# A change to a kernel

A Trainium2 kernel in raw Bass. Each change is traced through the code before it is run; then its result is given, and at the end why.

## The inputs

From the reference program:

~~~python
D_MODEL = 1024
BATCH = 1
SEQ = 256
DEPTH = 2
DEC_BATCH = 8
DEC_SEQ = 8
PAST_LEN = 1024
PAGE_SIZE = 128
N_A_LAYERS = DEPTH // 2
N_B_LAYERS = DEPTH - N_A_LAYERS
POOL_WINDOWS = (2, 4, 8, 16)
N_POOL_GROUPS = len(POOL_WINDOWS)
POOL_GROUP_DIM = D_MODEL // N_POOL_GROUPS
POOL_STATE = max(POOL_WINDOWS) - 1
N_HEADS = 16
HEAD_DIM = D_MODEL // N_HEADS
N_KV_HEADS = 4
HEADS_PER_KV = N_HEADS // N_KV_HEADS
CMP_BLOCK = 32
CMP_STRIDE = 16
CMP_HIDDEN = 2 * HEAD_DIM
SEL_BLOCK = 64
N_SEL = 16
WINDOW = 512
Q_BLOCK = 128
SEL_Q_BLOCK = 64
N_PAGED_SLOTS = 4
ROPE_THETA = 10000.0
SCALE = HEAD_DIM ** -0.5
N_GROUPS = 4
EXPERTS_PER_GROUP = 4
N_EXPERTS = N_GROUPS * EXPERTS_PER_GROUP
D_EXPERT = 512
TOP_K_INNER = 2
EPS = 1e-6
NEG = -1e30
TINY = 1e-30
BIG = 1e4
kernel_name = 'yoco_pool_nsa_hmoe_step'
~~~

The reference program's inputs, by name, type and shape:

~~~text
x_prompt: float32 [1, 256, 1024]
x_sample: float32 [8, 8, 1024]
state_pool: float32 [1, 8, 15, 1024]
cache_kv: float32 [80, 128, 4, 4, 64]
page_table: int32 [8, 8]
state_win: float32 [8, 512, 2, 4, 64]
norm_mix: float32 [2, 1024]
norm_ffn: float32 [2, 1024]
pool_w: float32 [1, 4, 256, 256]
pool_scale: float32 [1, 1024]
kv_norm: float32 [1024]
w_kv: float32 [1024, 1536]
k_norm: float32 [3, 64]
cmp_pe: float32 [2, 32, 64]
cmp_w1: float32 [2, 2048, 128]
cmp_b1: float32 [2, 128]
cmp_w2: float32 [2, 128, 64]
w_qg: float32 [1, 1024, 1072]
q_norm: float32 [1, 64]
w_o: float32 [1, 1024, 1024]
router_group: float32 [2, 1024, 4]
router_expert: float32 [2, 1024, 16]
w_gate_up: float32 [2, 16, 1024, 1024]
w_down: float32 [2, 16, 512, 1024]
~~~

## The kernel

This version passes the check below. Parts that the changes do not touch are left out, as marked.

~~~python
from contextlib import ExitStack, contextmanager
import concourse.bass as bass
from concourse import mybir
F32 = mybir.dt.float32
F32R = mybir.dt.float32r
I32 = mybir.dt.int32
ALU = mybir.AluOpType
ACT = mybir.ActivationFunctionType
AX = mybir.AxisListType
P = 128
D = 1024
KD = D // P
SEQ, NSEQ, STEPS = 256, 8, 8
NEWTOK = NSEQ * STEPS
TOK = SEQ + NEWTOK
TILE_ROWS = (P, P, NEWTOK)
NT = len(TILE_ROWS)
# ... lines 18 to 32 left out
NE, NG, EPG, FE = 16, 4, 4, 512
CAP = 64
SCALE = HD ** -0.5
EPS = 1e-6
NEG = -1e30
# ... lines 38 to 91 left out
class Steps:
    def __init__(self, eng, sem, base=0):
        self.eng, self.sem, self.n, self.base = eng, sem, 0, base
    def add(self, ins):
        ins.then_inc(self.sem, 1)
        self.n += 1
        self.eng.wait_ge(self.sem, self.base + self.n)
def build(nc, I, O):
    with ExitStack() as ctx:
        def sb(name, shape, dtype=F32):
            return ctx.enter_context(nc.sbuf_tensor(name, shape, dtype))
        M = {}
        M["H"] = sb("residual", [P, NT, D])
        M["C"] = sb("constants", [P, NCONST["C"]])
        M["gT"] = sb("gainsT", [P, 5, KD])
        M["stat"] = sb("row_stats", [P, 64])
# ... lines 108 to 111 left out
        M["ps"] = [ctx.enter_context(nc.psum_tensor(f"bank{i}", [P, 512], F32)) for i in range(8)]
        M["spill"] = nc.dram_tensor("ffn_input_T", [P, KD * TOK], F32, kind="Internal").ap()
# ... lines 114 to 129 left out
def region(nc, M, tag, words):
    with nc.sbuf_tensor("modelT_" + tag, [P, KD, TOK], F32) as XT, \
            nc.sbuf_tensor("arena_" + tag, [P, words], F32) as A:
# ... lines 133 to 135 left out
def new_sem(nc, M, name):
    M["sems"].append(nc.alloc_semaphore(name))
    return M["sems"][-1]
# ... lines 139 to 142 left out
def const(M, name, rows=P):
    table, at, w = CONST[name]
    return M[table][0:rows, at:at + w]
# ... lines 146 to 148 left out
        block = ctx.enter_context(nc.Block())
# ... lines 150 to 167 left out
        def _(dve):
            nc.vector.memset(M["gates"][:, :, :], 0.0)
            nc.vector.memset(M["stat"][:, :], 1.0)
def row_sums(act, scratch, stat, src, summed, rooted, scaled):
    for i, rows in enumerate(TILE_ROWS):
        act.activation(scratch[0:rows, :], src[0:rows, i, :], ACT.Square,
                       accum_out=stat[0:rows, i:i + 1]).then_inc(summed, 1)
        act.wait_ge(summed, i + 1)
    act.wait_ge(scaled, 1)
    act.activation(stat[:, 8:8 + NT], stat[:, 4:4 + NT], ACT.Sqrt).then_inc(rooted, 1)
def pool_operands(M):
    A, at = M["A"], 6 * D
    PM = A[:, at:at + NPOOL * NPM].rearrange("p (g n) -> p g n", g=NPOOL)
    at += NPOOL * NPM
    PW = A[:, at:at + NPOOL * 2 * GD].rearrange("p (g k n) -> p g k n", g=NPOOL, k=2)
    return A[:, 0:D], A[:, D:2 * D], A[:, 5 * D:6 * D], PM, PW
def pool_mixer(nc, I, O, M):
    A, H, XT, ps = M["A"], M["H"], M["XT"], M["ps"]
    gain, pscale, SP, PM, PW = pool_operands(M)
    XN = A[:, 2 * D:5 * D].rearrange("p (i n) -> p i n", i=NT)
    at = 6 * D + NPOOL * NPM + NPOOL * 2 * GD
    scratch = A[:, at:at + D]
    prod = A[:, at + D:at + 2 * D]
    stat = M["stat"]
    S = STATE * NSEQ
    with ExitStack() as ctx:
        sem = lambda n: new_sem(nc, M, n)
        rows_in, mats_in = M["pool_rows_in"], M["pool_mats_in"]
        summed, scaled, rooted = sem("pool_summed"), sem("pool_scaled"), sem("pool_rooted")
        chain, xn_ready = sem("pool_chain"), sem("pool_xn_ready")
        mixed, mix_copied = sem("pool_mixed"), sem("pool_mix_copied")
        projected, added, stored = sem("pool_projected"), sem("pool_added"), sem("pool_stored")
        block = ctx.enter_context(nc.Block())
        @block.sync
        def _(sp):
            sp.dma_start(O["new_pool_sample"][0, :, 0:STATE - STEPS, :],
                         I["state_pool"][0, :, STEPS:STATE, :]).then_inc(stored, 16)
            for n in range(RING):
                load_unit(sp, I, M, 0, n)
            sp.wait_ge(xn_ready, NT)
            sp.dma_start(O["new_pool_prompt"][0, 0], XN[P - STATE:P, 1, :]).then_inc(stored, 16)
            for b in range(NSEQ):
                sp.dma_start(O["new_pool_sample"][0, b, STATE - STEPS:STATE, :],
                             XN[b * STEPS:(b + 1) * STEPS, 2, :]).then_inc(stored, 16)
            sp.wait_ge(stored, 16 * (2 + NSEQ))
        @block.scalar
        def _(act):
            row_sums(act, scratch, stat, H, summed, rooted, scaled)
            for c in range(KD):
                act.wait_ge(mixed, c + 1)
                nc.scalar.copy(XT[:, c, :], ps[c % 2][:, 0:TOK]).then_inc(mix_copied, 1)
        @block.vector
        def _(dve):
# ... lines 221 to 226 left out
            for i, rows in enumerate(TILE_ROWS):
                for half in range(2):
                    dve.wait_ge(projected, 2 * i + half + 1)
                    cols = slice(half * 512, half * 512 + 512)
# ... lines 231 to 261 left out
def row_rstd(nc, dve, st, stat, summed, scaled, rooted, width):
    dve.wait_ge(summed, NT)
    nc.vector.tensor_scalar(stat[:, 4:4 + NT], stat[:, 0:NT], 1.0 / width, EPS, ALU.mult, ALU.add)\
        .then_inc(scaled, 1)
    dve.wait_ge(rooted, 1)
    st.add(nc.vector.reciprocal(stat[:, 12:12 + NT], stat[:, 8:8 + NT]))
def norm_transpose(nc, I, M, tag, targets):
    H, ps, stat, gT = M["H"], M["ps"], M["stat"], M["gT"]
    Z = M["A"][:, 31248:31248 + NT * D].rearrange("p (i n) -> p i n", i=NT)
    scratch = M["A"][:, 31248 + NT * D:31248 + (NT + 1) * D]
    ident = const(M, "ident")
    with ExitStack() as ctx:
        sem = lambda n: new_sem(nc, M, tag + n)
        summed, scaled, rooted, chain = sem("_summed"), sem("_scaled"), sem("_rooted"), sem("_chain")
        z_ready, turned, copied = sem("_z_ready"), sem("_turned"), sem("_copied")
        consts_in = sem("_constants_landed")
        block = ctx.enter_context(nc.Block())
        @block.sync
        def _(sp):
            sp.dma_start(M["CA"][:, :], I["attention_consts"]).then_inc(consts_in, 16)
            load_projections(sp, I, M)
            sp.wait_ge(consts_in, 16)
        @block.scalar
        def _(act):
            row_sums(act, scratch, stat, H, summed, rooted, scaled)
# ... lines 287 to 306 left out
        def _(pe):
            n = 0
            for i, rows in enumerate(TILE_ROWS):
                pe.wait_ge(z_ready, i + 1)
                for half in range(2):
                    if n >= 4:
                        pe.wait_ge(copied, n - 3)
                    for k in range(4):
                        c = 4 * half + k
                        last = pe.transpose(ps[n % 4][:, k * rows:(k + 1) * rows],
# ... lines 317 to 455 stand in the diff
@contextmanager
def weight_ring(nc, M, layer):
    with nc.sbuf_tensor(f"weight_ring{layer}", [P, RING, 2, D], F32) as M["ring"]:
        M["unit_in"] = [new_sem(nc, M, f"ffn{layer}_unit_landed{n}") for n in range(RING)]
        M["unit_used"] = new_sem(nc, M, f"ffn{layer}_unit_used")
        yield
        del M["ring"]
def load_unit(sp, I, M, layer, n):
    pair, j = divmod(n, UNITS)
    if j < KD:
        e, at, src = 2 * pair + j // 4, 2 * P * (j % 4), I["w_gate_up"]
    else:
        e, at, src = 2 * pair + j % 2, 2 * P * ((j - KD) // 2), I["w_down"]
    sp.dma_start(M["ring"][:, n % RING], src[layer][e, at:at + 2 * P, :].rearrange("(a p) n -> p a n", p=P))\
        .then_inc(M["unit_in"][n % RING], 16)
def ffn(nc, I, M, layer):
    with ExitStack() as ctx:
        def sb(name, shape, dtype=F32):
            return ctx.enter_context(nc.sbuf_tensor(f"ffn{layer}_{name}", shape, dtype))
        R = {
            "comb": sb("weights", [P, NT, NE]), "comb_over": sb("weights_over", [P, NT, NE]),
            "combp": sb("weight_parts", [P, NT, NE, 2], F32R), "member": sb("member", [P, NT, NE]),
# ... lines 478 to 549 stand in the diff
def moe(nc, I, M, R, layer):
    H, ps, XP, RW = M["H"], M["ps"], R["xp"], M["ring"]
    ident, slots = const(M, "ident"), const(M, "slots")
    unit_in, used = M["unit_in"], M["unit_used"]
    FH = FE // 2
    NM = 2 * NT
    with ExitStack() as ctx:
        def sb(name, shape, dtype=F32):
            return ctx.enter_context(nc.sbuf_tensor(f"moe{layer}_{name}", shape, dtype))
        SG = sb("gather", [P, 2, NT, BATCH * CAP], F32R)
        XS = sb("gatheredT", [P, 2, KD, BATCH * CAP])
        SIL, HR = sb("silu", [P, 2, FH]), sb("hidden", [P, 2, FH])
        HT = sb("hiddenT", [P, 2, 2, P])
        ST = sb("scatter", [P, 2, TOK], F32R)
        YP = sb("down_parts", [P, 2, 2, FE], F32R)
        WS = sb("slot_weight", [P, 2])
        sem = lambda n: new_sem(nc, M, f"moe{layer}_{n}")
        sg, gathered, xs = sem("gather_ready"), sem("rows_gathered"), sem("gatheredT_ready")
# ... lines 568 to 573 stand in the diff
            return 16 * (n // RING + 1)
        def ahead(p):
            b = p // BP + 1
            each = KD // BP
            return (b, range(each * (p % BP), each * (p % BP + 1))) if b < NBATCH else None
        def gathered_by(p):
            return min(KD * (NBATCH - 1), KD // BP * p)
        def gate_up_used(e):
# ... lines 582 to 589 stand in the diff
            def gather(b, chunks):
                if chunks[0] == 0:
                    pe.wait_ge(sg, b + 1)
                for c in chunks:
                    n = KD * b + c
                    reach(pe, xs, n - 2)
                    for part in range(2):
                        for i, rows in enumerate(TILE_ROWS):
                            last = pe.matmul(ps[5 + n % 3][:, 0:BATCH * CAP], XP[0:rows, part, i, c * P:(c + 1) * P],
# ... lines 599 to 601 left out
            def gate_up(e):
                b, x = e // BATCH, e % BATCH
                reach(pe, hid, e - 1)
                for k in range(KD):
# ... lines 606 to 614 left out
                    if k % 2:
                        last.then_inc(used, 1)
            def turn_hidden(e):
                pe.wait_ge(hid, e + 1)
                reach(pe, ht, e)
                for t in range(2):
                    last = pe.transpose(ps[2][:, t * P:(t + 1) * P], HR[:, e % 2, t * P:(t + 1) * P], ident)
                last.then_inc(hturned, 1)
            def turn_scatter(p):
                b, cols = 2 * p // BATCH, slice((2 * p % BATCH) * CAP, (2 * p % BATCH + 2) * CAP)
                reach(pe, added, NM * p)
                reach(pe, xs, KD + gathered_by(p))
                for i, rows in enumerate(TILE_ROWS):
# ... lines 628 to 633 stand in the diff
                last.then_inc(wsum, 1)
            def down(p):
                pe.wait_ge(ht, 2 * p + 2)
                reach(pe, yl, 2 * p)
                for c in range(NF):
                    n = UNITS * p + KD + 2 * (c // 2)
                    if c % 2 == 0:
                        pe.wait_ge(unit_in[n % RING], landings(n))
                        pe.wait_ge(unit_in[(n + 1) % RING], landings(n + 1))
# ... lines 643 to 680 left out
        def _(act):
            A = nc.scalar
# ... lines 683 to 689 left out
            def silu_of(e):
                act.wait_ge(used, gate_up_used(e))
                reach(act, hid, e - 1)
                act.activation(SIL[:, e % 2, :], ps[e % 2][:, 0:FH], ACT.Silu).then_inc(silu, 1)
            def copy_hidden(e):
                act.wait_ge(hturned, e + 1)
                if e >= 2:
                    act.wait_ge(used, UNITS * (e // 2))
                A.copy(HT[:, e % 2].rearrange("p t s -> p (t s)"), ps[2][:, 0:2 * P]).then_inc(ht, 1)
            def copy_scatter(p):
                act.wait_ge(sturned, p + 1)
                reach(act, scattered, NM * (p - 1))
                A.copy(ST[:, p % 2, :], ps[5][:, 0:TOK]).then_inc(st_ready, 1)
            def down_high(p):
                act.wait_ge(used, UNITS * (p + 1))
                act.wait_ge(ws, 2 * p + 2)
                reach(act, scattered, NM * p)
# ... lines 707 to 712 stand in the diff
                silu_of(2 * p + 1)
                copy_hidden(2 * p)
                copy_scatter(p)
# ... lines 716 to 720 left out
        def _(dve):
            V = nc.vector
            def build_gather(b):
                reach(dve, wsum, BP * (b - 1))
                V.tensor_tensor(SG[:, b % 2].rearrange("p i (r k) -> p i r k", r=BATCH),
                                slots.unsqueeze(1).unsqueeze(1).broadcast_to([P, NT, BATCH, CAP]),
                                R["rank"][:, :, BATCH * b:BATCH * (b + 1)].unsqueeze(3).broadcast_to([P, NT, BATCH, CAP]),
                                ALU.is_equal).then_inc(sg, 1)
# ... lines 729 to 732 left out
            def slot_weights(p):
                dve.wait_ge(wsum, p + 1)
                reach(dve, yl, 2 * (p - 1))
                for x in range(2):
                    r = slice(x * CAP, (x + 1) * CAP)
                    V.tensor_reduce(WS[r, p % 2:p % 2 + 1], ps[6][r, 2 * x:2 * x + 2], AX.X, ALU.add).then_inc(ws, 1)
            def down_low(p):
                for half in range(2):
                    dve.wait_ge(yh, 2 * p + half + 1)
                    V.scalar_tensor_tensor(YP[:, half, 1, :], ps[3 + half][:, :], WS[:, p % 2:p % 2 + 1],
                                           YP[:, half, 0, :].bitcast(F32), ALU.mult, ALU.subtract).then_inc(yl, 1)
            def add_sums(p):
                for t, rows in enumerate(TILE_ROWS):
                    for half in range(2):
                        m = 2 * t + half
                        dve.wait_ge(scattered, NM * p + m + 1)
# ... lines 749 to 754 stand in the diff
                hidden_of(2 * p)
                if p:
                    add_sums(p - 1)
# ... lines 758 to 760 left out
            add_sums(PAIRS - 1)
            dve.wait_ge(added, NM * PAIRS)
def moe_over(nc, I, M, R, layer):
    H, ps, comb = M["H"], M["ps"], R["comb_over"]
    with ExitStack() as ctx:
# ... lines 766 to 770 left out
        at = KD * 2 * FE + NF * D
        XT, SIL, HDN = part(at, KD, TOK), part(at + KD * TOK, NF, TOK), part(at + (KD + NF) * TOK, NF, TOK)
        sem = lambda n: new_sem(nc, M, f"over{layer}_{n}")
        x_in, w_in, turn = sem("x_landed"), sem("weights_landed"), sem("expert_turn")
        pair, silu, hid, y_ready, y_added = (sem("gate_up_ready"), sem("silu_ready"), sem("hidden_ready"),
                                             sem("y_ready"), sem("y_added"))
        block = ctx.enter_context(nc.Block())
        def over_list(eng, body, before=None):
# ... lines 779 to 787 left out
        def _(sp):
            def load_x():
                sp.dma_start(XT[:, :, :].rearrange("p k t -> p (k t)"), M["spill"]).then_inc(x_in, 16)
            def load(k, e):
                sp.wait_ge(turn, k + 1)
                sp.dma_start(GU[:, :, :], I["w_gate_up"][layer][bass.ds(e, 1)].rearrange("a (k p) n -> p (a k) n", p=P))\
                    .then_inc(w_in, 16)
                sp.dma_start(DN[:, :, :], I["w_down"][layer][bass.ds(e, 1)].rearrange("a (k p) n -> p (a k) n", p=P))\
                    .then_inc(w_in, 16)
            over_list(sp, load, load_x)
# ... lines 798 to 818 left out
        def _(act):
            def expert(k, e):
                for f in range(NF):
                    act.wait_ge(pair, k * NF + (f + 1))
                    act.activation(SIL[:, f, :], ps[2 * f][:, 0:TOK], ACT.Silu).then_inc(silu, 1)
            over_list(act, expert)
# ... lines 825 to 845 left out
        block = ctx.enter_context(nc.Block())
        @block.sync
        def _(sp):
            for i, rows in enumerate(TILE_ROWS):
                dst = O["y_prompt"][0, i * P:(i + 1) * P, :] if i < 2 else O["y_sample"].rearrange("b t d -> (b t) d")
                sp.dma_start(dst, M["H"][0:rows, i, :]).then_inc(stored, 16)
            sp.wait_ge(stored, 16 * NT)
# ... lines 853 to 875 left out
        for at in range(0, width - width % 512, 512):
# ... lines 877 to 879 left out
def project(nc, I, O, M):
    XT, XT2, ps, stat = M["XT"], view(M, Map.XT2, KD, TOK), M["ps"], M["stat"]
    WKV, WQG = view(M, Map.WKV, KD, 6 * NKV * HD), view(M, Map.WQG, KD, NH * HD + 3 * NH)
    HEADS = view(M, Map.HEADS, NT, 24, HD)
    KV, WN = view(M, Map.KVROWS, NT, 4 * NKV * HD), view(M, Map.WINROWS, NT, 2 * NKV * HD)
    QR = view(M, Map.QROPE, NT, NH, HD)
# ... lines 886 to 900 left out
        sem = lambda n: new_sem(nc, M, "proj_" + n)
        weights_in, gains_in = M["weights_in"], sem("gains_landed")
        product, copied, parts = sem("product_ready"), sem("product_copied"), sem("part_copied")
        squared, scaled, rooted = sem("squares_ready"), sem("mean_ready"), sem("root_ready")
        chain, roped, kv_stored, stored = sem("chain"), sem("rows_roped"), sem("prompt_rows_stored"), M["rows_stored"]
        block = ctx.enter_context(nc.Block())
# ... lines 907 to 1014 left out
def turn_heads(nc, I, O, M):
    ps, gates = M["ps"], M["gates"]
    HEADS, QR = view(M, Map.HEADS, NT, 24, HD), view(M, Map.QROPE, NT, NH, HD)
# ... lines 1018 to 1023 left out
    ident, stepsel, seqsel = const(M, "ident"), const(M, "stepsel", NEWTOK), const(M, "seqsel", NEWTOK)
    def query_pair(which, i, j, h):
        rows = TILE_ROWS[i]
        src, at = ((HEADS, 8), (QR, 0))[which]
# ... lines 1028 to 1030 left out
        rows = TILE_ROWS[i]
        src = KV[0:rows, i, 2] if br == 0 else WN[0:rows, i, 0]
# ... lines 1033 to 1035 left out
        for which in range(2):
# ... lines 1037 to 1040 left out
    for which in range(2):
# ... lines 1042 to 1046 left out
        sem = lambda n: new_sem(nc, M, "turn_" + n)
        turned, by_dve, by_act = sem("batch_turned"), sem("copied_by_dve"), sem("copied_by_act")
        zeroed, gl, gsum = sem("zeroed"), sem("gate_rows_spread"), sem("gates_summed")
        block = ctx.enter_context(nc.Block())
# ... lines 1051 to 1081 left out
        def _(act):
            for n in range(1, NB, 2):
                act.wait_ge(turned, n + 1)
                copy(n, True).then_inc(by_act, 1)
# ... lines 1086 to 1100 left out
        def _(pool):
            nc.gpsimd.memset(view(M, Map.QBN, 4 * 2 * P), 0.0)
            nc.gpsimd.memset(view(M, Map.W2, 2 * 3 * HD), 0.0)
            nc.gpsimd.memset(view(M, Map.CVP, NKV * 3 * HD), 0.0)
            nc.gpsimd.memset(view(M, Map.VP, 2 * 2 * NKV * 3 * HD), 0.0).then_inc(zeroed, 1)
            pool.wait_ge(zeroed, 1)
            for i in range(2):
                nc.gpsimd.tensor_copy(VP[:, i, 0, :, HD:2 * HD], KV[:, i, 3].rearrange("p (g d) -> p g d", g=NKV))
                nc.gpsimd.tensor_copy(VP[:, i, 1, :, HD:2 * HD], WN[:, i, 1].rearrange("p (g d) -> p g d", g=NKV))
# ... lines 1110 to 1114 left out
        which = page_id(sp, I, M, b, pg, "pages_raw")
# ... lines 1116 to 1123 left out
        which = page_id(sp, I, M, b, pg, "pages_sel")
# ... lines 1125 to 1127 left out
        half = slice(par * HD, (par + 1) * HD)
# ... lines 1129 to 1133 left out
    ps, OT = M["ps"], M["XT"]
# ... lines 1135 to 1156 left out
    ident, blockones, headsum, iota = const(M, "ident"), const(M, "blockones"), const(M, "headsum"), const(M, "iota")
# ... lines 1158 to 1163 left out
        sem = lambda n: new_sem(nc, M, "smp_" + n)
        w_in, rows_in, small_in = M["cmp_weights_in"], M["cmp_rows_in"], sem("small_landed")
# ... lines 1166 to 1178 left out
        qbr, score, masked, negmax, expd = (sem("roped_queries_ready"), sem("scores_ready"), sem("scores_masked"),
                                            sem("negmax_ready"), sem("exp_ready"))
        scaled, turned, copied, summed, own = (sem("scales_ready"), sem("probs_turned"), sem("turned_copied"),
                                               sem("values_summed"), sem("own_values_copied"))
        oturned, out, chain, cleared = sem("out_turned"), sem("out_copied"), sem("chain"), sem("mask_ends_cleared")
        block = ctx.enter_context(nc.Block())
# ... lines 1185 to 1204 left out
        def _(pool):
            for b in range(NSEQ):
                if b >= 2:
                    pool.wait_ge(cscore, b - 1)
                queries_of(nc, QSN, QBN, b, b % 2, qbn)
                if b >= 2:
                    pool.wait_ge(score, 4 * (b - 1))
                queries_of(nc, QSR, QBR, b, b % 2, qbr)
# ... lines 1213 to 1446 left out
            def copy_turned(b, q):
                act.wait_ge(turned, 4 * b + q + 1)
                if b and q == 0:
                    act.wait_ge(summed, b)
                if q < 3:
                    A.copy(PT[:, 4 * q:4 * q + 4, :].rearrange("p m t -> p (m t)"), ps[4][:, :]).then_inc(copied, 1)
                else:
                    A.copy(PT[:, 12, :], ps[4][:, 0:P])
                    A.copy(PT[0:NCS, 13, :], ps[4][0:NCS, P:2 * P]).then_inc(copied, 1)
# ... lines 1456 to 1614 left out
    ps, OT, H, gates = M["ps"], M["XT"], M["H"], M["gates"]
# ... lines 1616 to 1629 left out
    ident = const(M, "ident")
# ... lines 1631 to 1640 left out
        sem = lambda n: new_sem(nc, M, "attp_" + n)
# ... lines 1642 to 1644 left out
        score, masked, negmax, expd, scaled = (sem("scores_ready"), sem("scores_masked"), sem("negmax_ready"),
                                               sem("exp_ready"), sem("scales_ready"))
        turned, copied, summed, out, chain = (sem("probs_turned"), sem("turned_copied"), sem("values_summed"),
                                              sem("out_copied"), sem("chain"))
        product, shifted, added = sem("out_product_ready"), sem("out_product_shifted"), sem("out_product_added")
        block = ctx.enter_context(nc.Block())
        @block.sync
        def _(sp):
            sp.dma_start(WO, I["w_o"][0].rearrange("(k p) n -> p k n", p=P)).then_inc(wo_in, 16)
        @block.gpsimd
        def _(pool):
            nc.gpsimd.memset(PCM[:, :, :, NCP:], 0.0).then_inc(padded, 1)
# ... lines 1657 to 1780 left out
            def copy_turned(u):
                t, heads = pairs[u]
                w = 2 * (t + 1)
                for x in range(2):
                    n = 2 * u + x
                    act.wait_ge(turned, n + 1)
                    if x == 0 and u >= 2:
                        act.wait_ge(summed, u - 1)
                    nc.scalar.copy(PTP[:, n % 4, 0:w, :].rearrange("p m q -> p (m q)"), ps[4 + x][:, 0:w * P]).then_inc(copied, 1)
# ... lines 1790 to 1856 left out
            def add(src, tile, rows, half):
                hv = H[0:rows, tile, half * 512:(half + 1) * 512]
                V.tensor_tensor(hv, src, hv, ALU.add).then_inc(added, 1)
# ... lines 1860 to 1887 left out
        table, at, w = CONST[name]
# ... lines 1889 to 1893 left out
    grp, step = p // (HPG * STEPS), p % STEPS
# ... lines 1895 to 1908 left out
    put("first", np.tile(np.arange(NG, 0, -1), (P, 1)))
# ... lines 1910 to 1912 left out
    put("experts", np.tile(np.arange(NE), (P, 1)))
    half = HD // 2
    inv = np.float32(1.0) / (np.float32(10000.0) ** (np.arange(half, dtype=np.float32) * np.float32(2.0 / HD)))
    pos = np.zeros((P, NT), np.float32)
# ... lines 1917 to 1969 left out
    feed, I, O = {}, {}, {}
# ... lines 1971 to 1973 left out
        I[name] = nc.dram_tensor(f"in_{name}", a.shape, mybir.dt.from_np(a.dtype), kind="ExternalInput").ap()
# ... lines 1975 to 1979 left out
~~~

## The check

Each version is built for the chip and then run in the instruction-level simulator with its race detector on. The run must end, and the outputs must be finite and agree with the reference within bounds. A version can fail by a data race, a semaphore race, a deadlock, NaN or inf, wrong values, a read of memory that it has not written, or a refusal by the build. The simulator fills memory that was never written with NaN and refuses most reads of bytes that still belong to an earlier tile.

## Change 1, to the kernel above

~~~diff
--- before.py
+++ after.py
@@ -317,139 +317,13 @@
                                             Z[0:rows, i, c * P:(c + 1) * P], ident[0:rows, 0:rows])
                     last.then_inc(turned, 1)
                     n += 1
-def route(nc, I, M, R, layer):
-    XT, A, ps, comb = M["XT"], M["A"], M["ps"], R["comb"]
-    at = [0]
-    def take(n, k=1):
-        v = A[:, at[0]:at[0] + NT * n * k]
-        at[0] += NT * n * k
-        return v.rearrange("p (i n) -> p i n", i=NT)
-    WR = A[:, WR_AT:WR_AT + KD * (NG + NE)].rearrange("p (k n) -> p k n", k=KD)
-    L = take(NG + NE)
-    gbest, ghot, gkey, gkmax, gexp, gsum, gval = (take(1), take(NG), take(NG), take(1), take(NG), take(1), take(1))
-    le, prod = take(EPG), take(NE)
-    m1, m2, hot1, hot2, key, kmax, le2 = take(1), take(1), take(EPG), take(EPG), take(EPG), take(1), take(EPG)
-    diff, ratio, den, w1, w2, share = take(1), take(1), take(1), take(1), take(1), take(EPG)
-    hot2w = take(EPG)
-    first = const(M, "first")
-    def wide(x, n):
-        return x.broadcast_to([P, NT, n])
-    with ExitStack() as ctx:
-        sem = lambda n: new_sem(nc, M, f"route{layer}_{n}")
-        w_in, logits, chain = R["router_in"], sem("logits_ready"), sem("chain")
-        exp_in, exp_out = sem("exp_asked"), sem("exp_done")
-        member_in, ranks, spilled = sem("members_ready"), sem("ranks_ready"), sem("spilled")
-        block = ctx.enter_context(nc.Block())
-        @block.sync
-        def _(sp):
-            sp.dma_start(M["spill"], XT[:, :, :].rearrange("p k t -> p (k t)")).then_inc(spilled, 16)
-            if layer:
-                for n in range(EARLY, RING):
-                    load_unit(sp, I, M, layer, n)
-            sp.wait_ge(spilled, 16)
-        @block.tensor
-        def _(pe):
-            pe.wait_ge(w_in, 32)
-            for i, rows in enumerate(TILE_ROWS):
-                for k in range(KD):
-                    last = pe.matmul(ps[0][0:rows, 32 * i:32 * i + NG + NE], XT[:, k, i * P:i * P + rows], WR[:, k, :],
-                                     start=(k == 0), stop=(k == KD - 1))
-            last.then_inc(logits, 1)
-            pe.wait_ge(member_in, 1)
-            for i in range(NT + 1):
-                out = ps[1][:, i * NE:(i + 1) * NE]
-                for j in range(min(i, NT - 1) + 1):
-                    own = i == j
-                    last = pe.matmul(out, const(M, "before" if own and i < NT else "ones"), R["member"][:, j, :],
-                                     start=(j == 0), stop=(j == min(i, NT - 1)))
-            last.then_inc(ranks, 1)
-        @block.scalar
-        def _(act):
-            act.wait_ge(exp_in, 1)
-            act.activation(gexp, gkey, ACT.Exp).then_inc(exp_out, 1)
-            act.wait_ge(exp_in, 2)
-            act.activation(ratio, diff, ACT.Exp).then_inc(exp_out, 1)
-        @block.vector
-        def _(dve):
-            st = Steps(dve, chain)
-            V = nc.vector
-            st.add(V.memset(L, 0.0))
-            dve.wait_ge(logits, 1)
-            for i, rows in enumerate(TILE_ROWS):
-                st.add(V.tensor_copy(L[0:rows, i, :], ps[0][0:rows, 32 * i:32 * i + NG + NE]))
-            lg = L[:, :, 0:NG]
-            def hot_of(out, src, best, keyt, kmaxt, n):
-                st.add(V.tensor_reduce(best, src, AX.X, ALU.max))
-                st.add(V.tensor_tensor(keyt, src, wide(best, n), ALU.is_equal))
-                st.add(V.tensor_tensor(keyt, keyt, first.unsqueeze(1).broadcast_to([P, NT, n]), ALU.mult))
-                st.add(V.tensor_reduce(kmaxt, keyt, AX.X, ALU.max))
-                st.add(V.tensor_tensor(out, wide(kmaxt, n), first.unsqueeze(1).broadcast_to([P, NT, n]), ALU.is_equal))
-            hot_of(ghot, lg, gbest, gkey, gkmax, NG)
-            V.tensor_tensor(gkey, lg, wide(gbest, NG), ALU.subtract).then_inc(exp_in, 1)
-            dve.wait_ge(exp_out, 1)
-            st.add(V.tensor_reduce(gsum, gexp, AX.X, ALU.add))
-            st.add(V.reciprocal(gval, gsum))
-            st.add(V.tensor_tensor(prod.rearrange("p i (g e) -> p i g e", g=NG),
-                                   L[:, :, NG:].rearrange("p i (g e) -> p i g e", g=NG),
-                                   ghot.unsqueeze(3).broadcast_to([P, NT, NG, EPG]), ALU.mult))
-            st.add(V.tensor_reduce(le, prod.rearrange("p i (g e) -> p i e g", g=NG), AX.X, ALU.add))
-            hot_of(hot1, le, m1, key, kmax, EPG)
-            st.add(V.tensor_scalar(le2, hot1, NEG, None, ALU.mult))
-            st.add(V.tensor_tensor(le2, le2, le, ALU.add))
-            hot_of(hot2, le2, m2, key, kmax, EPG)
-            V.tensor_tensor(diff, m2, m1, ALU.subtract).then_inc(exp_in, 1)
-            dve.wait_ge(exp_out, 2)
-            st.add(V.tensor_scalar(den, ratio, 1.0, None, ALU.add))
-            st.add(V.reciprocal(den, den))
-            st.add(V.tensor_tensor(w1, den, gval, ALU.mult))
-            st.add(V.tensor_tensor(w2, w1, ratio, ALU.mult))
-            st.add(V.tensor_tensor(share, hot1, wide(w1, EPG), ALU.mult))
-            st.add(V.tensor_tensor(hot2w, hot2, wide(w2, EPG), ALU.mult))
-            st.add(V.tensor_tensor(share, share, hot2w, ALU.add))
-            st.add(V.tensor_tensor(comb[:, :, :].rearrange("p i (g e) -> p i g e", g=NG),
-                                   ghot.unsqueeze(3).broadcast_to([P, NT, NG, EPG]),
-                                   share.unsqueeze(2).broadcast_to([P, NT, NG, EPG]), ALU.mult))
-            member, rank, over = R["member"], R["rank"], R["comb_over"]
-            st.add(V.tensor_tensor(le2, hot1, hot2, ALU.add))
-            st.add(V.tensor_tensor(member[:, :, :].rearrange("p i (g e) -> p i g e", g=NG),
-                                   ghot.unsqueeze(3).broadcast_to([P, NT, NG, EPG]),
-                                   le2.unsqueeze(2).broadcast_to([P, NT, NG, EPG]), ALU.mult))
-            V.memset(member[NEWTOK:P, NT - 1, :], 0.0).then_inc(member_in, 1)
-            st.add(V.tensor_copy(R["combp"][:, :, :, 0], comb[:, :, :]))
-            st.add(V.tensor_tensor(R["combp"][:, :, :, 1], comb[:, :, :], R["combp"][:, :, :, 0].bitcast(F32), ALU.subtract))
-            dve.wait_ge(ranks, 1)
-            pos = ps[1][:, 0:NT * NE].rearrange("p (i e) -> p i e", i=NT)
-            st.add(V.tensor_scalar(rank[:, :, :], pos, 1.0, None, ALU.add))
-            st.add(V.tensor_tensor(rank[:, :, :], rank[:, :, :], member[:, :, :], ALU.mult))
-            st.add(V.tensor_scalar(rank[:, :, :], rank[:, :, :], -1.0, None, ALU.add))
-            st.add(V.tensor_scalar(over[:, :, :], rank[:, :, :], float(CAP), None, ALU.is_ge))
-            st.add(V.tensor_tensor(over[:, :, :], over[:, :, :], comb[:, :, :], ALU.mult))
-            flag, count, hit = R["list"][0:1, 0:NE], R["list"][0:1, NE:2 * NE], A[0:1, 4400:4400 + MAXOVER * NE]
-            st.add(V.tensor_scalar(flag, ps[1][0:1, NT * NE:(NT + 1) * NE], float(CAP), None, ALU.is_gt))
-            st.add(V.tensor_copy(count, flag))
-            step = 1
-            while step < NE:
-                tmp = A[0:1, 4380:4380 + NE]
-                st.add(V.tensor_copy(tmp, count))
-                st.add(V.tensor_tensor(count[:, step:], tmp[:, step:], tmp[:, 0:NE - step], ALU.add))
-                step *= 2
-            hitv = hit.rearrange("p (k e) -> p k e", k=MAXOVER)
-            ranked = const(M, "experts", 1)[:, 0:MAXOVER].unsqueeze(2).broadcast_to([1, MAXOVER, NE])
-            st.add(V.tensor_tensor(hitv, count.unsqueeze(1).broadcast_to([1, MAXOVER, NE]), ranked, ALU.subtract))
-            st.add(V.tensor_scalar(hit, hit, 1.0, None, ALU.is_equal))
-            st.add(V.tensor_tensor(hitv, hitv, flag.unsqueeze(1).broadcast_to([1, MAXOVER, NE]), ALU.mult))
-            st.add(V.tensor_tensor(hitv, hitv, const(M, "experts", 1).unsqueeze(1).broadcast_to([1, MAXOVER, NE]), ALU.mult))
-            ids = R["list"][0:1, 2 * NE:2 * NE + MAXOVER]
-            st.add(V.tensor_reduce(ids, hitv, AX.X, ALU.add))
-            st.add(V.tensor_copy(R["over"][0:1, 0:MAXOVER], ids))
-            st.add(V.tensor_copy(R["over"][0:1, MAXOVER:MAXOVER + 1], count[:, NE - 1:NE]))
 MAXOVER = min(NE, 2 * TOK // (CAP + 1))
 NF = FE // P
-WR_AT = 5 * D
+ROUTE = 420
 PAIRS = NE // 2
 UNITS = KD + NF
 RING = 13
-EARLY = 4
+EARLY = 5
 BATCH = 8
 NBATCH = NE // BATCH
 BP = BATCH // 2
@@ -478,72 +352,233 @@
             "rank": sb("rank", [P, NT, NE]), "list": sb("over_list", [1, 3 * NE]),
             "over": sb("over_ids", [1, MAXOVER + 1], I32),
             "xp": sb("x_parts", [P, 2, NT, D], F32R),
-            "router_in": new_sem(nc, M, f"ffn{layer}_router_weights_landed"),
+            "route": sb("route", [P, ROUTE]), "total": sb("expert_totals", [1, NE]),
         }
         with region(nc, M, f"f{layer}", 8192):
-            ffn_input(nc, I, M, R, layer)
-            route(nc, I, M, R, layer)
+            ffn_front(nc, I, M, R, layer)
         moe(nc, I, M, R, layer)
         moe_over(nc, I, M, R, layer)
-def ffn_input(nc, I, M, R, layer):
+def ffn_front(nc, I, M, R, layer):
     H, XT, ps, stat, XP = M["H"], M["XT"], M["ps"], M["stat"], R["xp"]
     XN = M["A"][:, 0:NT * D].rearrange("p (i n) -> p i n", i=NT)
-    scratch, gain = M["A"][:, 3 * D:4 * D], M["A"][:, 4 * D:5 * D]
-    ident = const(M, "ident")
+    scratch, square, gain = M["A"][:, 3 * D:4 * D], M["A"][:, 4 * D:5 * D], M["A"][:, 5 * D:6 * D]
+    WR = M["A"][:, 6 * D:6 * D + KD * (NG + NE)].rearrange("p (k n) -> p k n", k=KD)
+    ident, first = const(M, "ident"), const(M, "first")
+    T = router_tables(R)
     with ExitStack() as ctx:
-        sem = lambda n: new_sem(nc, M, f"ffnin{layer}_" + n)
-        gain_in, summed, scaled, rooted, chain = (sem("gain_landed"), sem("summed"), sem("scaled"), sem("rooted"),
-                                                  sem("chain"))
+        sem = lambda n: new_sem(nc, M, f"front{layer}_" + n)
+        gain_in, w_in, summed, scaled, rooted, chain = (sem("gain_landed"), sem("router_weights_landed"), sem("summed"),
+                                                        sem("scaled"), sem("rooted"), sem("chain"))
         xn_ready, high, turned, by_dve, by_act = (sem("xn_ready"), sem("high_ready"), sem("turned"),
                                                   sem("copied_by_dve"), sem("copied_by_act"))
+        logits, member_in, ranks, spilled = sem("logits_ready"), sem("members_ready"), sem("ranks_ready"), sem("spilled")
+        groups = sem("group_steps")
         block = ctx.enter_context(nc.Block())
         @block.sync
         def _(sp):
             sp.dma_start(gain, I["norm_ffn"][layer:layer + 1, :].broadcast_to([P, D])).then_inc(gain_in, 16)
-            WR = M["A"][:, WR_AT:WR_AT + KD * (NG + NE)].rearrange("p (k n) -> p k n", k=KD)
             for cols, name in ((slice(0, NG), "router_group"), (slice(NG, NG + NE), "router_expert")):
-                sp.dma_start(WR[:, :, cols], I[name][layer].rearrange("(k p) n -> p k n", p=P)).then_inc(R["router_in"], 16)
+                sp.dma_start(WR[:, :, cols], I[name][layer].rearrange("(k p) n -> p k n", p=P)).then_inc(w_in, 16)
             if layer:
                 for n in range(EARLY):
                     load_unit(sp, I, M, layer, n)
+            sp.wait_ge(by_dve, NT)
+            sp.wait_ge(by_act, NT)
+            sp.dma_start(M["spill"], XT[:, :, :].rearrange("p k t -> p (k t)")).then_inc(spilled, 16)
+            sp.wait_ge(spilled, 16)
         @block.scalar
         def _(act):
-            row_sums(act, scratch, stat, H, summed, rooted, scaled)
-            for i, rows in enumerate(TILE_ROWS):
+            for n, i in enumerate((0, 2)):
+                rows = TILE_ROWS[i]
+                act.activation(scratch[0:rows, :], H[0:rows, i, :], ACT.Square, accum_out=stat[0:rows, i:i + 1]).then_inc(summed, 1)
+                act.wait_ge(summed, n + 1)
+            act.wait_ge(scaled, 1)
+            act.activation(stat[:, 8:8 + NT], stat[:, 4:4 + NT], ACT.Sqrt).then_inc(rooted, 1)
+            def copy_high(i):
+                rows = TILE_ROWS[i]
                 act.wait_ge(xn_ready, i + 1)
                 nc.scalar.copy(XP[0:rows, 0, i, :], XN[0:rows, i, :]).then_inc(high, 1)
+            def copy_turned(i):
+                rows = TILE_ROWS[i]
                 act.wait_ge(turned, 2 * i + 2)
                 nc.scalar.copy(XT[:, 4:8, i * P:i * P + rows],
                                ps[(2 * i + 1) % 4][:, 0:4 * rows].rearrange("p (k t) -> p k t", k=4)).then_inc(by_act, 1)
+            copy_high(0)
+            copy_turned(0)
+            copy_high(1)
+            copy_turned(1)
+            copy_turned(2)
+            copy_high(2)
+        @block.gpsimd
+        def _(pool):
+            for i, rows in enumerate(TILE_ROWS):
+                pool.wait_ge(high, i + 1)
+                nc.gpsimd.tensor_tensor(XP[0:rows, 1, i, :], XN[0:rows, i, :], XP[0:rows, 0, i, :].bitcast(F32), ALU.subtract)
+        @block.tensor
+        def _(pe):
+            def turn(i):
+                rows = TILE_ROWS[i]
+                pe.wait_ge(xn_ready, i + 1)
+                if i == 2:
+                    pe.wait_ge(by_dve, 1)
+                    pe.wait_ge(by_act, 1)
+                for half in range(2):
+                    for k in range(4):
+                        c = 4 * half + k
+                        last = pe.transpose(ps[(2 * i + half) % 4][:, k * rows:(k + 1) * rows],
+                                            XN[0:rows, i, c * P:(c + 1) * P], ident[0:rows, 0:rows])
+                    last.then_inc(turned, 1)
+            def score(i):
+                rows = TILE_ROWS[i]
+                pe.wait_ge(by_dve, i + 1)
+                pe.wait_ge(by_act, i + 1)
+                if i == 0:
+                    pe.wait_ge(w_in, 32)
+                for k in range(KD):
+                    last = pe.matmul(ps[4][0:rows, 32 * i:32 * i + NG + NE], XT[:, k, i * P:i * P + rows], WR[:, k, :],
+                                     start=(k == 0), stop=(k == KD - 1))
+                last.then_inc(logits, 1)
+            turn(0)
+            turn(1)
+            score(0)
+            turn(2)
+            score(1)
+            score(2)
+            pe.wait_ge(member_in, 1)
+            flat = R["member"][:, :, :].rearrange("p i e -> p (i e)")
+            pe.matmul(ps[5][:, 0:NT * NE], const(M, "before"), flat, start=True, stop=False, skip_group_check=True)
+            pe.matmul(ps[5][:, NE:NT * NE], const(M, "ones"), flat[:, 0:(NT - 1) * NE], start=False, stop=False, skip_group_check=True)
+            pe.matmul(ps[5][:, 2 * NE:NT * NE], const(M, "ones"), flat[:, 0:NE], start=False, stop=True, skip_group_check=True)\
+                .then_inc(ranks, 1)
+            for i in range(NT):
+                last = pe.matmul(ps[6][:, 0:NE], const(M, "ones"), R["member"][:, i, :], start=(i == 0), stop=(i == NT - 1))
+            last.then_inc(ranks, 1)
         @block.vector
         def _(dve):
             st = Steps(dve, chain)
+            V = nc.vector
+            V.tensor_tensor_reduce(square, H[:, 1, :], H[:, 1, :], 1.0, 0.0, ALU.mult, ALU.add, stat[:, 1:2]).then_inc(summed, 1)
             row_rstd(nc, dve, st, stat, summed, scaled, rooted, D)
             dve.wait_ge(gain_in, 16)
-            for i, rows in enumerate(TILE_ROWS):
-                nc.vector.scalar_tensor_tensor(XN[0:rows, i, :], H[0:rows, i, :], stat[0:rows, 12 + i:13 + i],
-                                               gain[0:rows, :], ALU.mult, ALU.mult).then_inc(xn_ready, 1)
-            for i, rows in enumerate(TILE_ROWS):
+            def normed(i):
+                rows = TILE_ROWS[i]
+                V.scalar_tensor_tensor(XN[0:rows, i, :], H[0:rows, i, :], stat[0:rows, 12 + i:13 + i],
+                                       gain[0:rows, :], ALU.mult, ALU.mult).then_inc(xn_ready, 1)
+            def copy_turned(i):
+                rows = TILE_ROWS[i]
                 dve.wait_ge(turned, 2 * i + 1)
-                nc.vector.tensor_copy(XT[:, 0:4, i * P:i * P + rows],
-                                      ps[(2 * i) % 4][:, 0:4 * rows].rearrange("p (k t) -> p k t", k=4)).then_inc(by_dve, 1)
-                dve.wait_ge(high, i + 1)
-                nc.vector.tensor_tensor(XP[0:rows, 1, i, :], XN[0:rows, i, :], XP[0:rows, 0, i, :].bitcast(F32),
-                                        ALU.subtract)
-        @block.tensor
-        def _(pe):
-            n = 0
-            for i, rows in enumerate(TILE_ROWS):
-                pe.wait_ge(xn_ready, i + 1)
-                for half in range(2):
-                    if n >= 4:
-                        pe.wait_ge((by_dve, by_act)[half], i - 1)
-                    for k in range(4):
-                        c = 4 * half + k
-                        last = pe.transpose(ps[n % 4][:, k * rows:(k + 1) * rows],
-                                            XN[0:rows, i, c * P:(c + 1) * P], ident[0:rows, 0:rows])
-                    last.then_inc(turned, 1)
-                    n += 1
+                V.tensor_copy(XT[:, 0:4, i * P:i * P + rows],
+                              ps[(2 * i) % 4][:, 0:4 * rows].rearrange("p (k t) -> p k t", k=4)).then_inc(by_dve, 1)
+            normed(0)
+            normed(1)
+            copy_turned(0)
+            normed(2)
+            copy_turned(1)
+            st.add(V.memset(T["L"], 0.0))
+            copy_turned(2)
+            dve.wait_ge(logits, NT)
+            cols = ps[4][:, 0:32 * NT].rearrange("p (i n) -> p i n", i=NT)[:, :, 0:NG + NE]
+            V.tensor_copy(T["L"][:, 0:2], cols[:, 0:2]).then_inc(groups, 1)
+            st.add(V.tensor_copy(T["L"][0:NEWTOK, 2:3], cols[0:NEWTOK, 2:3]))
+            dve.wait_ge(groups, 1)
+            lg, le = T["L"][:, :, 0:NG], T["L"][:, :, NG:].rearrange("p i (g e) -> p i g e", g=NG)
+            four = lambda v: v.unsqueeze(3).broadcast_to([P, NT, NG, EPG])
+            fg = first.unsqueeze(1).broadcast_to([P, NT, NG])
+            fe = first.unsqueeze(1).unsqueeze(1).broadcast_to([P, NT, NG, EPG])
+            wide = lambda v: v.broadcast_to([P, NT, NG])
+            key, kmax, le2 = T["key"], T["kmax"], T["le2"]
+            V.tensor_reduce(T["gbest"], lg, AX.X, ALU.max).then_inc(groups, 1)
+            st.add(V.tensor_reduce(T["m1"], le, AX.X, ALU.max))
+            dve.wait_ge(groups, 2)
+            V.tensor_tensor(T["gkey"], lg, wide(T["gbest"]), ALU.is_equal).then_inc(groups, 1)
+            st.add(V.tensor_tensor(key, le, four(T["m1"]), ALU.is_equal))
+            dve.wait_ge(groups, 3)
+            V.tensor_tensor(T["gkey"], T["gkey"], fg, ALU.mult).then_inc(groups, 1)
+            st.add(V.tensor_tensor(key, key, fe, ALU.mult))
+            dve.wait_ge(groups, 4)
+            V.tensor_reduce(T["gkmax"], T["gkey"], AX.X, ALU.max).then_inc(groups, 1)
+            st.add(V.tensor_reduce(kmax, key, AX.X, ALU.max))
+            dve.wait_ge(groups, 5)
+            V.tensor_tensor(T["ghot"], wide(T["gkmax"]), fg, ALU.is_equal).then_inc(groups, 1)
+            st.add(V.tensor_tensor(T["hot1"], four(kmax), fe, ALU.is_equal))
+            st.add(V.tensor_scalar(le2, T["hot1"], NEG, None, ALU.mult))
+            st.add(V.tensor_tensor(le2, le2, le, ALU.add))
+            st.add(V.tensor_reduce(T["m2"], le2, AX.X, ALU.max))
+            st.add(V.tensor_tensor(key, le2, four(T["m2"]), ALU.is_equal))
+            st.add(V.tensor_tensor(key, key, fe, ALU.mult))
+            st.add(V.tensor_reduce(kmax, key, AX.X, ALU.max))
+            st.add(V.tensor_tensor(T["hot2"], four(kmax), fe, ALU.is_equal))
+            st.add(V.tensor_tensor(le2, T["hot1"], T["hot2"], ALU.add))
+            dve.wait_ge(groups, 6)
+            member, rank = R["member"], R["rank"]
+            st.add(V.tensor_tensor(member[:, :, :].rearrange("p i (g e) -> p i g e", g=NG), four(T["ghot"]), le2, ALU.mult))
+            V.memset(member[NEWTOK:P, NT - 1, :], 0.0).then_inc(member_in, 1)
+            dve.wait_ge(ranks, 1)
+            st.add(V.scalar_tensor_tensor(rank[:, :, :], ps[5][:, 0:NT * NE].rearrange("p (i e) -> p i e", i=NT), 1.0,
+                                          member[:, :, :], ALU.add, ALU.mult))
+            st.add(V.tensor_scalar(rank[:, :, :], rank[:, :, :], -1.0, None, ALU.add))
+            dve.wait_ge(ranks, 2)
+            st.add(V.tensor_copy(R["total"][0:1, :], ps[6][0:1, 0:NE]))
+def router_tables(R):
+    at, T = [0], {}
+    def take(name, *dims):
+        n = NT
+        for d in dims:
+            n *= d
+        v = R["route"][:, at[0]:at[0] + n]
+        at[0] += n
+        if len(dims) == 1:
+            T[name] = v.rearrange("p (i n) -> p i n", i=NT)
+        else:
+            T[name] = v.rearrange("p (i g e) -> p i g e", i=NT, g=dims[0])
+    take("L", NG + NE)
+    take("gbest", 1), take("gkey", NG), take("gkmax", 1), take("ghot", NG)
+    take("m1", NG), take("m2", NG), take("kmax", NG)
+    take("key", NG, EPG), take("le2", NG, EPG), take("hot1", NG, EPG), take("hot2", NG, EPG)
+    take("gsub", NG), take("diff", NG), take("gsum", 1), take("den", NG)
+    assert at[0] <= ROUTE, at
+    return T
+def router_weights(nc, dve, M, R, exp_in, exp_out, ready, chain):
+    V, T = nc.vector, router_tables(R)
+    st = Steps(dve, chain)
+    comb, over, rank = R["comb"], R["comb_over"], R["rank"]
+    four = lambda v: v.unsqueeze(3).broadcast_to([P, NT, NG, EPG])
+    lg = T["L"][:, :, 0:NG]
+    V.tensor_tensor(T["gsub"], lg, T["gbest"].broadcast_to([P, NT, NG]), ALU.subtract).then_inc(exp_in, 1)
+    V.tensor_tensor(T["diff"], T["m2"], T["m1"], ALU.subtract).then_inc(exp_in, 1)
+    dve.wait_ge(exp_out, 2)
+    st.add(V.tensor_reduce(T["gsum"], T["gsub"], AX.X, ALU.add))
+    st.add(V.tensor_scalar(T["den"], T["diff"], 1.0, None, ALU.add))
+    st.add(V.tensor_tensor(T["den"], T["den"], T["gsum"].broadcast_to([P, NT, NG]), ALU.mult))
+    st.add(V.reciprocal(T["den"], T["den"]))
+    st.add(V.tensor_tensor(T["den"], T["den"], T["ghot"], ALU.mult))
+    st.add(V.tensor_tensor(T["diff"], T["diff"], T["den"], ALU.mult))
+    st.add(V.tensor_tensor(T["hot1"], T["hot1"], four(T["den"]), ALU.mult))
+    st.add(V.tensor_tensor(T["hot2"], T["hot2"], four(T["diff"]), ALU.mult))
+    st.add(V.tensor_tensor(comb[:, :, :].rearrange("p i (g e) -> p i g e", g=NG), T["hot1"], T["hot2"], ALU.add))
+    st.add(V.tensor_copy(R["combp"][:, :, :, 0], comb[:, :, :]))
+    V.tensor_tensor(R["combp"][:, :, :, 1], comb[:, :, :], R["combp"][:, :, :, 0].bitcast(F32), ALU.subtract).then_inc(ready, 1)
+    st.add(V.tensor_scalar(over[:, :, :], rank[:, :, :], float(CAP), None, ALU.is_ge))
+    st.add(V.tensor_tensor(over[:, :, :], over[:, :, :], comb[:, :, :], ALU.mult))
+    flag, count, hit = R["list"][0:1, 0:NE], R["list"][0:1, NE:2 * NE], R["route"][0:1, 0:MAXOVER * NE]
+    st.add(V.tensor_scalar(flag, R["total"][0:1, :], float(CAP), None, ALU.is_gt))
+    st.add(V.tensor_copy(count, flag))
+    step = 1
+    while step < NE:
+        tmp = R["route"][0:1, MAXOVER * NE:MAXOVER * NE + NE]
+        st.add(V.tensor_copy(tmp, count))
+        st.add(V.tensor_tensor(count[:, step:], tmp[:, step:], tmp[:, 0:NE - step], ALU.add))
+        step *= 2
+    hitv = hit.rearrange("p (k e) -> p k e", k=MAXOVER)
+    ranked = const(M, "experts", 1)[:, 0:MAXOVER].unsqueeze(2).broadcast_to([1, MAXOVER, NE])
+    st.add(V.tensor_tensor(hitv, count.unsqueeze(1).broadcast_to([1, MAXOVER, NE]), ranked, ALU.subtract))
+    st.add(V.tensor_scalar(hit, hit, 1.0, None, ALU.is_equal))
+    st.add(V.tensor_tensor(hitv, hitv, flag.unsqueeze(1).broadcast_to([1, MAXOVER, NE]), ALU.mult))
+    st.add(V.tensor_tensor(hitv, hitv, const(M, "experts", 1).unsqueeze(1).broadcast_to([1, MAXOVER, NE]), ALU.mult))
+    ids = R["list"][0:1, 2 * NE:2 * NE + MAXOVER]
+    st.add(V.tensor_reduce(ids, hitv, AX.X, ALU.add))
+    st.add(V.tensor_copy(R["over"][0:1, 0:MAXOVER], ids))
+    st.add(V.tensor_copy(R["over"][0:1, MAXOVER:MAXOVER + 1], count[:, NE - 1:NE]))
 def reach(eng, sem, value):
     if value > 0:
         eng.wait_ge(sem, value)
@@ -568,6 +603,7 @@
         silu, hid, hturned, ht = sem("silu_ready"), sem("hidden_ready"), sem("hidden_turned"), sem("hiddenT_ready")
         sturned, st_ready, wsum, ws = (sem("scatter_turned"), sem("scatter_ready"), sem("slot_weight_summed"),
                                        sem("slot_weight_ready"))
+        exp_in, exp_out, weighed, wchain = sem("exp_asked"), sem("exp_done"), sem("weights_ready"), sem("weights_chain")
         yh, yl, scattered, added = sem("down_high"), sem("down_low"), sem("scattered"), sem("added")
         block = ctx.enter_context(nc.Block())
         def landings(n):
@@ -582,8 +618,8 @@
             return UNITS * (e // 2) + 4 * (e % 2) + 4
         @block.sync
         def _(sp):
-            for n in range(RING, UNITS * PAIRS):
-                sp.wait_ge(used, n - RING + 1)
+            for n in range(EARLY if layer else RING, UNITS * PAIRS):
+                reach(sp, used, n - RING + 1)
                 load_unit(sp, I, M, layer, n)
         @block.tensor
         def _(pe):
@@ -628,6 +664,8 @@
                     last = pe.transpose(ps[5][:, i * P:i * P + rows], SG[0:rows, b % 2, i, cols].bitcast(F32),
                                         ident[0:rows, 0:rows])
                 last.then_inc(sturned, 1)
+                if p == 0:
+                    pe.wait_ge(weighed, 1)
                 for i, rows in enumerate(TILE_ROWS):
                     rhs = R["combp"][0:rows, i, 2 * p:2 * p + 2, :].rearrange("p a b -> p (a b)")
                     last = pe.matmul(ps[6][:, 0:4], SG[0:rows, b % 2, i, cols], rhs, start=(i == 0), stop=(i == NT - 1))
@@ -707,6 +745,11 @@
                 for half in range(2):
                     A.activation(YP[:, half, 0, :], ps[3 + half][:, :], ACT.Copy, scale=WS[:, p % 2:p % 2 + 1])\
                         .then_inc(yh, 1)
+            T = router_tables(R)
+            act.wait_ge(exp_in, 1)
+            act.activation(T["gsub"], T["gsub"], ACT.Exp).then_inc(exp_out, 1)
+            act.wait_ge(exp_in, 2)
+            act.activation(T["diff"], T["diff"], ACT.Exp).then_inc(exp_out, 1)
             copy_gathered(0, range(KD))
             for p in range(PAIRS):
                 silu_of(2 * p)
@@ -749,6 +792,7 @@
                         hv = H[0:rows, t, half * 512:(half + 1) * 512]
                         V.tensor_tensor(hv, ps[5 + m % 3][0:rows, :], hv, ALU.add).then_inc(added, 1)
             build_gather(0)
+            router_weights(nc, dve, M, R, exp_in, exp_out, weighed, wchain)
             for p in range(PAIRS):
                 if p % BP == 0 and p // BP + 1 < NBATCH:
                     build_gather(p // BP + 1)
~~~

### Trace

1. The diff, hunk by hunk.
- `route` goes; its weights, logits and rank matmuls (banks 0, 1) go with it. `WR_AT` becomes `ROUTE = 420`; `EARLY` goes from 4 to 5.
- `ffn`: `router_in` is replaced by SBUF `route` [128,420] and `total` [1,16]; `ffn_front` replaces two calls.
- `ffn_front`: merges norm, transpose (banks 0-3), logits (bank 4), ranks (bank 5) and totals (bank 6). Tile 1's squares move to the vector engine, the low parts to gpsimd. New semaphores include `groups` and `w_in`.
- `router_tables` and `router_weights`: new helpers over `route`, `comb`, `combp`, `list` and `over`.
- `moe`: new `exp_in`, `exp_out`, `weighed`, `wchain`; the loads start at `EARLY`; PE waits on `weighed`; scalar does two Exp; vector calls `router_weights`.

2. Space and shapes. `router_tables` takes, per tile, 20+1+4+1+4 = 30, then 12 for `m1`, `m2`, `kmax`, 64 for the four expert tables, and 4+4+1+4 = 13. That is 119, times 3 = 357, inside 420. The arena of 8192 words holds `XN` (0-3071), `scratch`, `square`, `gain` (to 6143) and `WR` (6144-6303). Growth is about 1.7 KiB per partition, which is small.

3. Transposes and copies. PE runs turn(0) into banks 0,1, turn(1) into banks 2,3, then score(0). Does turn(2) overwrite banks 0,1 too early? It waits `by_dve` 1 and `by_act` 1, which are the copies out of those banks. Score(i) waits both copies of tile i. Scalar order is high0, turned0, high1, turned1, turned2, high2; vector order is normed0, normed1, copy0, normed2, copy1, copy2. turn(2) needs `xn_ready` 3, given after copy0, which needs only `turned` 1. No cycle appears.

4. Logits. Bank 4 receives 20 columns at 0, 32 and 64, in sequential groups. Tile 2 writes 64 rows only; the copies read tiles 0-1 whole and `cols[0:NEWTOK, 2:3]`, and the memset of `L` covers the rest. The `logits` wait is for all 3. Never-written bank bytes are not read.

5. Interleaved vector steps. `groups` and `chain` are each incremented by vector alone. After the first copy (`groups` 1) and the second (`st.add` waits), `dve.wait_ge(groups, 1)` closes the pair. Middle trip: `gkey` times `fg` follows `groups` 3, and `key` follows its own chain wait. Last: `member` follows `groups` 6, which covers `ghot`. These read-after-write pairs are ordered.

6. Ranks. Does the subset accumulation in bank 5 keep values right? The first matmul has start over 48 columns; the second adds tile 0's members to tile 1 and tile 1's to tile 2; the third adds tile 0's to tile 2. The bits for columns 16-47 are set by the first, so both accumulate, as the Trainium skill's PSUM page describes for a matmul without `first_mm`. `ranks` 1 precedes the bank 5 read while PE writes bank 6; the totals read waits `ranks` 2. PE is the only incrementer.

7. Row sums. Formerly `row_sums` on scalar incremented `summed` alone. Now scalar runs, for n=0 and tile 0, `act.activation(scratch[0:rows, :], ...).then_inc(summed, 1)` and `act.wait_ge(summed, 1)`; for n=1 and tile 2 the same, with a wait for 2. Vector runs `V.tensor_tensor_reduce(square, ...).then_inc(summed, 1)` on tile 1 with no wait ahead of it in this block. Who meets `summed >= 1`? Either scalar's tile 0 increment or vector's tile 1 increment. If vector finishes first, the scalar wait passes while its own tile 0 activation has not signalled. At n=1, value 2 can come from scalar tile 0 plus vector tile 1, before tile 2 ends.

8. Is there a line that orders the two increments? Vector's instruction stands first in its stream; its next wait is `dve.wait_ge(summed, NT)` in `row_rstd`. Scalar's first wait is the one in question. No semaphore links them earlier. The vector wait for 3 is sound, needing every increment, and so `scaled` follows all three; the final numbers are protected. The two scalar waits remain partial counts on a semaphore with two producers.

9. What else hangs on those waits? Tile 0 and tile 2 both write `scratch`, rows 0-127 and 0-63. The wait for 1 was the only thing ordering that overwrite, so it is no longer proved either. The Trainium skill's VectorE page puts 1024 fp32 elements at about (1024+151)/0.96 ns, near 1.2 us, and the ScalarE page gives an ACTIVATE about 186-280 + 853 ns; the two finish close together. The ambiguity does not depend on which wins.

10. Moe waits. `exp_in` is raised only by vector, `exp_out` only by scalar; the waits 1 and 2 have one producer each. Vector sends `sg` before `router_weights`, so PE's gather proceeds; scalar answers the Exps before `copy_gathered`; PE waits `weighed` only at p=0 after `sturned`. No cycle. `combp` is written before `weighed`, and its first half is closed by `st.add`.

11. `hit` takes 9 × 16 = 144 words of `route`, `tmp` 16 more, over `L` through part of `key`; their readers finished. Weight units 5-12 in layer 1 are now issued by `moe`; `reach` skips non-positive counts, and unit 13 waits for `used` 1. For layer 0 the range starts at 13 as before.

12. Gpsimd subtraction: each tile waits `high` i+1, which follows `xn_ready`; operands are SBUF only. `XP` part 1 is consumed in a later block.

13. Weighing. Deadlock, stale memory and values close in the printed lines. In `ffn_front` `tensor_tensor_reduce` is a new call whose builder acceptance the Trainium skill does not state; a refusal is a lesser chance. The firm finding is `act.wait_ge(summed, n + 1)`, met by increments of two unordered engines, on every schedule, at the start of the first ffn. The scratch overwrite is a consequence and ranks second as a data race. The forecast is a semaphore race.

Verdict before the run: it fails with a semaphore race (chance of passing: 6 in 100).

### Result

The version failed with a semaphore race.

~~~text
SemaphoreRace: Activation (I-269) waits for semaphore $129 front0_summed >= 1, which can be met by Activation (I-267) (incremented it to 1) and also by DVE (I-10661) (incremented it to 2): on hardware the wait may pass after either.
~~~

## Trying a fix

Step 7 found this: Activation I-269 waits for `front0_summed` >= 1, I-267 is Activation's increment to 1, and DVE's I-10661 raises it to 2. DVE's sum needs its own count, with `row_rstd` waiting for Activation's two; `st.add` on `chain` supplies it.

~~~diff
--- before.py
+++ after.py
@@ -260,6 +260,6 @@
                                              start=(k == 0), stop=(k == 1))
                     last.then_inc(projected, 1)
-def row_rstd(nc, dve, st, stat, summed, scaled, rooted, width):
-    dve.wait_ge(summed, NT)
+def row_rstd(nc, dve, st, stat, summed, scaled, rooted, width, count=NT):
+    dve.wait_ge(summed, count)
     nc.vector.tensor_scalar(stat[:, 4:4 + NT], stat[:, 0:NT], 1.0 / width, EPS, ALU.mult, ALU.add)\
         .then_inc(scaled, 1)
@@ -458,6 +458,6 @@
             st = Steps(dve, chain)
             V = nc.vector
-            V.tensor_tensor_reduce(square, H[:, 1, :], H[:, 1, :], 1.0, 0.0, ALU.mult, ALU.add, stat[:, 1:2]).then_inc(summed, 1)
-            row_rstd(nc, dve, st, stat, summed, scaled, rooted, D)
+            st.add(V.tensor_tensor_reduce(square, H[:, 1, :], H[:, 1, :], 1.0, 0.0, ALU.mult, ALU.add, stat[:, 1:2]))
+            row_rstd(nc, dve, st, stat, summed, scaled, rooted, D, NT - 1)
             dve.wait_ge(gain_in, 16)
             def normed(i):
~~~

Only Activation now raises `summed`, so its waits for 1 and 2 name tiles 0 and 2 and order the reuse of `scratch`. DVE waits for `chain` 1 and `summed` 2 before reading three sums; other callers keep `NT`. `Steps` counts the added increment, and no space is added. The remaining risk is a fault hidden later, in the paired `groups` steps, the bank 5 accumulation or `router_weights`; their counts close on paper. Chance of passing: 86 in 100.

The patched version passed the check.

The pass confirms that `summed`, raised by scalar alone and awaited at `NT - 1`, meets no race, and that the steps the forecast doubted hold in this check; it shows nothing of a chip, where the patched version was not run. The patch cures the fault. The sum of tile 1 stays on the vector engine beside scalar's two, so no part of the change is given up. The two hunks were tested only together.

## Why change 1 failed

The rule comes from the message: a wait for a partial count must not be one that increments of two unordered engines can meet. Before the change, `row_sums` on scalar was the only producer of the `summed` counts that it waited for.

On a chip the code points to no harm (not run). Vector's wait for 3 needs all three increments, the Sqrt waits for `scaled`, and no printed line of `ffn_front` reads what the activations leave in `scratch`. The Trainium skill also gives ScalarE a strict FIFO queue.

The trace in hindsight. Steps 7 and 8 decided it, and they hold: two producers of `summed`, with no link before scalar's wait. Recounted and correct: 119 × 3 = 357 words of 420, 9 × 16 = 144 words for `hit`, `used` 1 for unit 13, `groups` 6 before `member`.

The possible `scratch` overwrite of step 9 was not reported. In the patched version scalar's wait for 1 again rests on scalar's own increment, which orders that overwrite. Step 13's doubt whether the builder accepts `tensor_tensor_reduce` is settled: the patched version keeps the call and passes. The pass also bears out steps 3 to 6 and 10 to 12 on deadlock, stale reads and values, as far as this check reaches. The timing in step 9 was an estimate and decided nothing.

To carry over. When part of a loop moves to another engine but still increments the same semaphore, check every intermediate wait on that semaphore: a wait for the full total stays sound, while a wait for a partial count can be met by either engine, unless the increments that it does not count are ordered after the wait or after those that it counts.
